# A change to a kernel

A Trainium2 kernel in raw Bass. Each change is traced through the code before it is run; then its result is given, and at the end why.

## The inputs

From the reference program:

~~~python
D_MODEL = 1024
BATCH = 1
SEQ = 1024
DEPTH = 1
DEC_BATCH = 8
DEC_SEQ = 1
PAST_LEN = 4096
PAGE_SIZE = 128
N_META = 16
SSD_HEADS = 8
SSD_HEAD_DIM = 64
SSD_WIDTH = SSD_HEADS * SSD_HEAD_DIM
SSD_GROUPS = 2
D_STATE = 64
CONV_W = 4
CONV_DIM = SSD_WIDTH + 2 * SSD_GROUPS * D_STATE
SSD_CHUNK = 128
MLA_HEADS = 8
QK_NOPE = 64
QK_ROPE = 32
QK_DIM = QK_NOPE + QK_ROPE
V_DIM = 64
MLA_WIDTH = MLA_HEADS * V_DIM
Q_LORA = 384
KV_LORA = 256
ROPE_THETA = 10000.0
Q_BLOCK = 128
ATTN_SCALE = QK_DIM ** -0.5
D_FF = -(-8 * D_MODEL // (3 * 256)) * 256
EPS = 1e-6
IN_COLS = SSD_WIDTH + CONV_DIM + SSD_HEADS + Q_LORA + KV_LORA + QK_ROPE
IN_SPLITS = (SSD_WIDTH, SSD_WIDTH + CONV_DIM, SSD_WIDTH + CONV_DIM + SSD_HEADS,
             SSD_WIDTH + CONV_DIM + SSD_HEADS + Q_LORA, IN_COLS - QK_ROPE)
kernel_name = 'hybrid_ssd_mla_meta_decoder_step'
~~~

The reference program's inputs, by name, type and shape:

~~~text
x_prompt: float32 [1, 1024, 1024]
x_sample: float32 [8, 1, 1024]
cache_kv_latent: float32 [1, 320, 128, 256]
cache_k_rope: float32 [1, 320, 128, 32]
state_conv: float32 [1, 8, 3, 768]
state_ssm: float32 [1, 8, 8, 64, 64]
page_table: int32 [8, 32]
meta_tokens: float32 [16, 1024]
attn_norm_g: float32 [1, 1024]
w_in: float32 [1, 1024, 1960]
conv_w: float32 [1, 4, 768]
conv_b: float32 [1, 768]
dt_bias: float32 [1, 8]
a_log: float32 [1, 8]
d_skip: float32 [1, 8]
ssd_norm_g: float32 [1, 512]
q_norm_g: float32 [1, 384]
w_uq: float32 [1, 384, 768]
kv_norm_g: float32 [1, 256]
w_ukv: float32 [1, 256, 1024]
q_head_g_nope: float32 [1, 64]
q_head_g_rope: float32 [1, 16]
k_head_g_nope: float32 [1, 64]
k_head_g_rope: float32 [1, 16]
mla_out_g: float32 [1, 512]
w_out: float32 [1, 1024, 1024]
ffn_norm_g: float32 [1, 1024]
w_gate: float32 [1, 1024, 2816]
w_up: float32 [1, 1024, 2816]
w_down: float32 [1, 2816, 1024]
~~~

## The kernel

This version passes the check below. Parts that the changes do not touch are left out, as marked.

~~~python
import math
from collections import namedtuple
from contextlib import ExitStack
import concourse.bass as bass
from concourse import mybir
F32 = mybir.dt.float32
F32R = mybir.dt.float32r
I32 = mybir.dt.int32
ALU = mybir.AluOpType
ACT = mybir.ActivationFunctionType
AXX = mybir.AxisListType.X
RMAX = bass.bass_isa.ReduceOp.max
# ... lines 13 to 154 left out
    S = {n: sem(n) for n in names}
# ... lines 156 to 991 left out
        def split_product(dst, hi, lo, w_hi, w_lo, name, before=None):
# ... lines 993 to 1703 left out
        self.S = {n: sem(n) for n in names}
# ... lines 1705 to 1756 left out
        S, ps, ssq, sraw, rs, steps = self.S, self.ps, self.ssq[p], self.sraw[p], self.rs, self.dve_steps
# ... lines 1758 to 1797 left out
        S, steps, row = self.S, self.dve_steps, lambda i: self.mg[:, i, :]
# ... lines 1799 to 1879 left out
    S, pool_steps, dve_steps = d.S, d.pool_steps, d.dve_steps
# ... lines 1881 to 2275 left out
    S = {x: sem(f"{x}_then_{THEN[x][0]}" if x in THEN else x) for x in names}
# ... lines 2277 to 2451 left out
            if i == 2:
                dve.wait_ge(d.stored, 32)
                keep_norms(0)
            keep_norms(i - 1)
            if i < LAST:
                residual(i)
    @block.tensor
    def _(pe):
        def turn_ssd(i):
            R = rows(i)
            rows_loaded(pe, i)
            after(pe, "mv0_ready", i)
            for k in range(4):
                ins = pe.transpose(ps[:, 0, k * P:k * P + R], ys[i % 2][0:R, k * P:(k + 1) * P], ident[0:R, 0:R])
            out(ins, "ysT_ready")
        def turn_att(i):
            R = rows(i)
            pe.wait_ge(S["at_normed"], i + 1)
            after(pe, "mv1_ready", i)
            for k in range(4):
                ins = pe.transpose(ps[:, 1, k * P:k * P + R], at[i % 2][0:R, k * P:(k + 1) * P], ident[0:R, 0:R])
            out(ins, "atT_ready")
        def turn_norms(i):
            R = rows(i)
            pe.wait_ge(S["n_ready"], i + 1)
            for j, name in enumerate(("nTa", "nTb")):
                after(pe, name + "_copied", i)
                for k in range(4):
                    ins = pe.transpose(ps[:, 6 + j, k * P:k * P + R], n[i % 2][0:R, (4 * j + k) * P:(4 * j + k + 1) * P],
                                       ident[0:R, 0:R])
                out(ins, name + "_ready")
        def between(i, k):
            if i == 0 and k == 6:
                d.max_turned(pe, NS - 1)
            if i == 1 and k == 0:
                d.max_spread(pe, NS - 1)
            if i == 1 and k == 3:
                d.weigh(pe, NS - 1, 1)
            if i == 1 and k == 5:
                d.gather_output(pe, NS - 1)
            if i == 1 and k == 7:
                d.up(pe)
            if k == (4 if i == 0 else 2) and i < LAST:
                turn_ssd(i + 1)
                turn_att(i + 1)
            if i == 2 and k == 4:
                pe.wait_ge(d.S["att_done"], 1)
                turn_norms(0)
            if i == 2 and k == 6 or i > 2 and k == 4:
                turn_norms(i - 1)
        def project(i):
            R = rows(i)
            after(pe, "h_done", i - 1)
            for k in range(KM):
                between(i, k)
                if k % 4 == 0:
                    pe.wait_ge(S["mix_lo_done"], i * 2 + k // 4 + 1)
                if i == 0:
                    weights.wait_low(pe, k)
                for c in range(2):
                    cols = slice(c * 512, (c + 1) * 512)
                    for m, w in ((mix_hi, weights.hi), (mix_hi, weights.lo), (mix_lo, weights.hi)):
                        ins = pe.matmul(ps[0:R, 2 + 2 * (i % 2) + c, :], m[i % 2][:, k, 0:R], w[:, k, cols],
                                        start=(k == 0 and w is weights.hi and m is mix_hi),
                                        stop=(k == KM - 1 and m is mix_lo))
            out(ins, "o_ready")
        turn_ssd(0)
        d.scores_back(pe, NS - 1, NG - 1)
        turn_att(0)
        for i in range(NT + 1):
            project(i)
    ctx.close()
    for i in range(2):
        S[f"x_loaded{i}"], S[f"rows_loaded{i}"] = x_loaded[i], weights.rows_loaded[i]
    return Earlier(S, pool_steps, dve_steps)
def ffn_block(nc, a, s, ps, h, nT_hi, nT_lo, up, regions, earlier):
    ctx = ExitStack()
    sem = lambda name: ctx.enter_context(nc.semaphore("f_" + name))
    KF = FF // P
    PARTS = KF // 2
# ... lines 2532 to 2539 stand in the diff
    turned = [Arena(nc, regions.w_lo.base, 8 * HK * HC), Arena(nc, regions.w_hi.base, 8 * HK * (HC + NS))]
    after_turned = turned[1].base + 4 * turned[1].size
    small = Arena(nc, after_turned, (up.halves.base - P - after_turned) // 4)
    at_h0 = Arena(nc, h_base, D)
    s_area = [Arena(nc, h_base + 4 * 5 * D, 4 * D), Arena(nc, h_base + 4 * D, 4 * D)]
    a_area = [up.halves, Arena(nc, m_base, 4 * KD * P)]
    rest = Arena(nc, m_base + 16 * KD * P, (regions.top - m_base) // 4 - 4 * KD * P)
    t_hi, t_lo, t_raw = [], [], []
    for p in range(2):
        view = turned[p].views()
        t_hi.append([view(f"f_t_hi{p}{t}", [P, HK, HC + NS * p], F32R) for t in range(4)])
        t_lo.append([view(f"f_t_lo{p}{t}", [P, HK, HC + NS * p], F32R) for t in range(4)])
        view = turned[p].views(4 * HK * (HC + NS * p))
        t_raw.append([view(f"f_t_raw{p}{t}", [P, HK, HC + NS * p]) for t in range(4)])
    a_hi, a_lo, s_hi, s_lo, s_raw = [up.hi], [up.lo], [], [], []
    a_raw = [a_area[q].views(2 * KD * P)(f"f_a_raw{q}", [P, 2, KD, P]) for q in range(2)]
    view = a_area[1].views()
    a_hi.append(view("f_a_hi1", [P, 2, KD, P], F32R))
    a_lo.append(view("f_a_lo1", [P, 2, KD, P], F32R))
    for q in range(2):
        view = s_area[q].views()
        s_hi.append(view(f"f_s_hi{q}", [P, 4, HK, P], F32R))
        s_lo.append(view(f"f_s_lo{q}", [P, 4, HK, P], F32R))
        s_raw.append(s_area[q].views(4 * HK * P)(f"f_s_raw{q}", [P, 4, HK, P]))
    view = small.views()
    s1, s2 = [[view(f"f_{n}{q}", [P, HC + NS]) for q in range(2)] for n in ("s1", "s2")]
    s3, c22 = view("f_s3", [P, HC + NS]), view("f_c22", [P, HC + NS])
    hid_s, sum_s = [view(f"f_hid_s{q}", [P, 2, CG]) for q in range(2)], view("f_sum_s", [P, 2, NS])
    acc_s = small.views()("f_acc_s", [P, 512])
    view, last = at_h0.views(), rest.views()
    ea = [view(f"f_ea{q}", [P, HC]) for q in range(2)]
    eb = [view("f_eb0", [P, HC + NS]), last("f_eb1", [P, HC + NS])]
    view = s_area[0].views()
    st_s = rest.views(HC + NS)("f_st_s", [NS, 2])
    n_s, nv_s = view("f_n_s", [NS, D]), view("f_nv_s", [P, KD, NS])
    hid_areas = Arena(nc, up.halves.base - P, up.halves.size + P // 4), Arena(nc, m_base, (regions.top - m_base) // 4)
    hid_raw = [hid_areas[q].views()(f"f_hid_raw{q}", [P, 2, COLS]) for q in range(2)]
    view = hid_areas[0].views()
    hid_lo, hid_hi = [view("f_hid_lo0", [P, 2, COLS], F32R)], [view("f_hid_hi0", [P, 2, COLS], F32R)]
    view = hid_areas[1].views()
    hid_lo.append(view("f_hid_lo1", [P, 2, COLS], F32R))
    hid_hi.append(view("f_hid_hi1", [P, 2, COLS], F32R))
    view = s_area[0].views()
    wd_raw, wd_hi = view("f_wd_raw", [P, 2, D]), [view("f_wd_hi0", [P, 2, D], F32R)]
    wd_lo = [regions.w_lo.views()("f_wd_lo0", [P, 2, D], F32R)]
    view = regions.w_hi.views()
    wd_hi.append(view("f_wd_hi1", [P, 2, D], F32R))
    wd_lo.append(view("f_wd_lo1", [P, 2, D], F32R))
    y = regions.n_hi.views()("f_y", [P, NT, D])
    h_again = regions.n_lo.views()("f_h_again", [P, NT, D])
    hs_again = at_h0.views()("f_hs_again", [NS, D])
    names = """s_by_dve s_squared s_rstd s_turned w_sums p1_ready p2_ready p3_ready p4_ready p5_ready p6_ready p7_ready
    s1_done taken tanh_a tanh_b hid_a hid_b down_ready added""".split()
    S = {x: sem(x) for x in names}
    FROM = {}
    for first, (then, count) in THEN.items():
        S[then], FROM[then] = earlier.S[first], count
    S["w_hi_done"], S["w_lo_done"] = up.hi_done, up.lo_done
    FROM["w_hi_done"] = FROM["w_lo_done"] = 2
    w_loaded = [sem(f"w_loaded{j}") for j in range(2)]
    hs_stored, hs_loaded, y_stored = sem("hs_stored"), sem("hs_loaded"), sem("y_stored")
    hid_stored = [sem(f"hid_stored{q}") for q in range(2)]
    pool_steps, dve_steps = earlier.pool_steps, earlier.dve_steps
    block = ctx.enter_context(nc.Block())
    T1, T3, T2, T4 = range(4)
    T_MADE = {T1: 3, T3: 3, T2: 5, T4: 7}
    P1, P6, P7, P5, P2, P4, P3 = range(7)
    GL, UL, GR, UR = range(4)
    T_READ = {T1: 4, T3: 5, T2: 6, T4: 7}
    def out(ins, name):
        ins.then_inc(S[name], 1)
    def wait(eng, name, n):
        eng.wait_ge(S[name], FROM.get(name, 0) + n)
    def after(eng, name, n):
        if n > 0:
            wait(eng, name, n)
    def direct(u):
        return u in DIRECT
    def nth(u):
        return sum(direct(v) == direct(u) for v in range(u))
# ... lines 2620 to 2623 left out
        before = sum(2 if direct(v) else 6 for v in range(u))
# ... lines 2625 to 2756 left out
    def _(act):
# ... lines 2758 to 2822 left out
        high_turned(0, T1)
        high_turned(0, T3)
        tanh_left(0)
        tanh_right(0)
        high_turned(0, T2)
        high_turned(0, T4)
# ... lines 2829 to 2835 left out
        for t in (T1, T3, T2, T4):
# ... lines 2837 to 2854 left out
    def _(dve):
# ... lines 2856 to 2859 left out
        def turn_sums(p, steps):
# ... lines 2861 to 2864 left out
            whole, extra = t_raw[p][T3][:, :, :], slice(HC, HC + NS)
            tt = lambda o, x, z, op: dve.tensor_tensor(out=o, in0=x, in1=z, op=op)
            for n in steps:
                if n == 1:
                    if p == 1:
                        tt(t_raw[1][T1][:, :, extra], hi(lo_k, slice(SEQ, COLS)), lo(lo_k, slice(SEQ, COLS)), ADD)
                    tt(t[T1], hi(lo_k, right), hi(lo_k, left), SUB)
                    ins = tt(whole, hi(hi_k, wide), hi(lo_k, wide), SUB)
                if n == 2:
                    tt(t[T1], t[T1], lo(lo_k, right), ADD)
                    ins = tt(whole, whole, lo(hi_k, wide), ADD)
                if n == 3:
                    tt(t[T1], t[T1], lo(lo_k, left), SUB)
                    ins = tt(whole, whole, lo(lo_k, wide), SUB)
                if n == 4:
                    ins = tt(t[T2], hi(hi_k, right), t[T1], SUB)
                if n == 5:
                    if p == 1:
                        dve.tensor_scalar(t_raw[1][T2][:, :, extra], t_raw[1][T3][:, :, extra], 1.0, None, ALU.mult)
                    ins = tt(t[T2], t[T2], lo(hi_k, right), ADD)
                if n == 6:
                    ins = tt(t[T4], hi(hi_k, left), t[T2], SUB)
                    if p == 1:
                        dve.memset(t_raw[1][T4][:, :, extra], 0.0)
                if n == 7:
                    ins = tt(t[T4], t[T4], lo(hi_k, left), ADD)
# ... lines 2891 to 2928 left out
            wait(dve, "p7_ready", nth(u) + 1)
            wait(dve, "taken", taken(u, P6))
            take(dve.tensor_tensor(out=s3[:, 0:n], in0=ps[:, bank(u, P7), 0:n], in1=s2[q][:, 0:n], op=ADD))
            wait(dve, "p5_ready", nth(u) + 1)
            wait(dve, "taken", taken(u, P7))
            dve.tensor_tensor(out=c22[:, 0:n], in0=ps[:, bank(u, P5), 0:n], in1=s3[:, 0:n], op=ADD)
            take(dve.tensor_tensor(out=s2[q][:, 0:n], in0=ps[:, bank(u, P5), 0:n], in1=s2[q][:, 0:n], op=ADD))
        def left(u):
            q = slot(u)
            wait(dve, "p2_ready", nth(u) + 1)
            take(dve.tensor_tensor(out=s1[q][:, 0:HC], in0=ps[:, bank(u, P2), 0:HC], in1=s1[q][:, 0:HC], op=ADD))
            wait(dve, "p4_ready", nth(u) + 1)
            wait(dve, "taken", taken(u, P5))
            take(dve.tensor_tensor(out=s3[:, 0:HC], in0=ps[:, bank(u, P4), 0:HC], in1=s3[:, 0:HC], op=ADD))
            wait(dve, "tanh_a", u + 1)
            dve_steps(dve, dve.scalar_tensor_tensor(out=ea[q][:, :], in0=ea[q][:, :], scalar=1.0, in1=s1[q][:, 0:HC],
                                                    op0=ADD, op1=ALU.mult))
            wait(dve, "taken", taken(u, P4))
            out(dve.scalar_tensor_tensor(out=ea[q][:, :], in0=ea[q][:, :], scalar=0.5, in1=s3[:, 0:HC],
                                         op0=ALU.mult, op1=ALU.mult), "hid_a")
        def right(u):
            q, n = slot(u), width(u)
            wait(dve, "p3_ready", nth(u) + 1)
            wait(dve, "taken", taken(u, P5))
            take(dve.tensor_tensor(out=s2[q][:, 0:n], in0=ps[:, bank(u, P3), 0:n], in1=s2[q][:, 0:n], op=ADD))
        def finish_right(u):
            q, n = slot(u), width(u)
            wait(dve, "tanh_b", u + 1)
            wait(dve, "taken", taken(u, P3))
            dve_steps(dve, dve.scalar_tensor_tensor(out=eb[q][:, 0:n], in0=eb[q][:, 0:n], scalar=1.0, in1=s2[q][:, 0:n],
                                                    op0=ADD, op1=ALU.mult))
            out(dve.scalar_tensor_tensor(out=eb[q][:, 0:n], in0=eb[q][:, 0:n], scalar=0.5, in1=c22[:, 0:n],
                                         op0=ALU.mult, op1=ALU.mult), "hid_b")
        def low_down(i):
            q = i % 2
            wait(dve, "hid_hi_done", 2 * i + 2)
            wait(dve, "hid_s_done", i + 1)
            out(dve.tensor_tensor(out=hid_lo[q][:, 1, :], in0=hid_raw[q][:, 1, :], in1=f32(hid_hi[q][:, 1, :]), op=SUB), "down_lo_dve")
            wait(dve, "p4_ready", nth(UNITS - 2) + 1)
            wait(dve, "wd_hi_done", 2 * i + 2)
            out(dve.tensor_tensor(out=wd_lo[q][:, 1, :], in0=wd_raw[:, 1, :], in1=f32(wd_hi[q][:, 1, :]), op=SUB), "down_lo_dve")
        def add(i, t):
            n, at = i * NT + t, down_bank(i * NT + t)
            rows_ = y[:, t, :].rearrange("p (c n) -> p c n", c=2)
            wait(dve, "down_ready", n + 1)
            if i == 0:
                out(dve.tensor_scalar(rows_, ps[:, at:at + 2, :], 1.0, None, ALU.mult), "added")
                return
            if i == 6 + t // 2:
                wait(dve, "h_loaded", 16 * 4)
                dve_steps(dve, dve.tensor_tensor(out=y[:, t, :], in0=h_again[:, t, :], in1=y[:, t, :], op=ADD))
            out(dve.tensor_tensor(out=rows_, in0=ps[:, at:at + 2, :], in1=rows_, op=ADD), "added")
        rows_ = h[0:NS, 0, :].rearrange("p (c n) -> p c n", c=2)
        out(dve.tensor_tensor(out=rows_, in0=ps[0:NS, 2:4, :], in1=rows_, op=ADD), "s_by_dve")
        turn_sums(0, (1, 2, 3))
        wait(dve, "s_rstd", 1)
        out(dve.tensor_scalar(n_s[:, :], h[0:NS, 0, :], st_s[:, 1:2], None, ALU.mult), "s_by_dve")
        turn_sums(0, (4, 5))
        wait(dve, "s_turned", 1)
        out(dve.tensor_tensor(out=nv_s[:, :, :], in0=ps[:, 3, 0:KD * NS].rearrange("p (k r) -> p k r", k=KD),
                              in1=bc(regions.ffn_g[:, :], NS, 2), op=ALU.mult), "s_by_dve")
        wait(dve, "s_by_dve", 3)
        dve_steps(dve, dve.tensor_scalar(nT_hi[:, :, SEQ:SEQ + NS], nv_s[:, :, :], 1.0, None, ALU.mult))
        out(dve.tensor_tensor(out=nT_lo[:, :, SEQ:SEQ + NS], in0=nv_s[:, :, :], in1=f32(nT_hi[:, :, SEQ:SEQ + NS]), op=SUB), "s_by_dve")
        turn_sums(0, (6, 7))
        products(0)
        for t, n in ((T1, 1), (T3, 2), (T2, 3), (T4, 4)):
            low_turned(0, t, n)
        products(1)
        weight_sums(2)
        wait(dve, "s_by_dve", 4)
        dve.wait_ge(up.lo_done, 2)
        turn_sums(1, (1, 2))
        products(2)
        turn_sums(1, (3,))
        products(3)
        turn_sums(1, (4, 5, 6, 7))
        wait(dve, "consts", 1)
        for u in range(4, UNITS):
            if direct(u):
# ... lines 3009 to 3015 stand in the diff
                if not direct(u - 1):
                    finish_right(u - 1)
                third_sum(u)
                if u == UNITS - 1:
                    low_down(0)
                left(u)
                right(u)
            if u % 2 == 0 and u // 2 + 1 < KF:
                weight_sums(u // 2 + 1)
        finish_right(UNITS - 1)
        for i in range(PARTS):
            if i == PARTS - 1:
                wait(dve, "sample_down", PARTS)
                out(dve.tensor_scalar(acc_s[:, :], ps[:, 2, :], 1.0, None, ALU.mult), "acc_done")
            for t in range(NT):
                add(i, t)
                if t == 5 and i + 1 < PARTS:
                    low_down(i + 1)
                if i == PARTS - 1 and t == 2:
                    wait(dve, "sample_ready", 1)
                    dve.wait_ge(hs_loaded, 16)
                    rows_ = hs_again[:, :].rearrange("p (c n) -> p c n", c=2)
                    out(dve.tensor_tensor(out=rows_, in0=ps[0:NS, 2:4, :], in1=rows_, op=ADD), "sample_done")
    @block.tensor
    def _(pe):
        def reuse(u, j):
            n = places.index((u, j))
            if n >= 8:
                wait(pe, *freed(*places[n - 8]))
        def rows_split(u, j):
            f = u // 2
            if f == 0:
                pe.wait_ge(up.lo_done, j + 1)
            elif f == 1:
                wait(pe, "w_lo_done", 1 + j)
            else:
                wait(pe, "w_lo_done", split_before(f) + (1, 4)[j])
        def group(u, at):
            q, j, cols = (u // 2) % 2, at % 2, halves(u % 2)[0 if at < GR else 2]
            n = HC if at < GR else width(u)
            rows_split(u, j)
            reuse(u, at)
            for k in range(KD):
                for m, (w, x) in enumerate(((a_hi, nT_hi), (a_hi, nT_lo), (a_lo, nT_hi))):
                    ins = pe.matmul(ps[:, bank(u, at), 0:n], w[q][:, j, k, :], x[:, k, cols],
                                    start=(k == 0 and m == 0), stop=(k == KD - 1 and m == 2))
            out(ins, ("gate_ready", "up_ready")[j])
        def turn_samples():
            wait(pe, "s_by_dve", 2)
            for k in range(KD):
                ins = pe.transpose(ps[:, 3, k * NS:(k + 1) * NS], n_s[:, k * P:(k + 1) * P], regions.ident[0:NS, 0:NS])
            out(ins, "s_turned")
        def product(name, at, n, w_hi, w_lo, x_hi, x_lo):
            for k in range(HK):
                for j, (w, x) in enumerate(((w_hi, x_hi), (w_hi, x_lo), (w_lo, x_hi))):
                    ins = pe.matmul(ps[:, at, 0:n], w(k), x(k), start=(k == 0 and j == 0), stop=(k == HK - 1 and j == 2))
            out(ins, name)
        def weight(u, j, d):
            q = (u // 2) % 2
            return (lambda k: a_hi[q][:, j, HK * d + k, :]), (lambda k: a_lo[q][:, j, HK * d + k, :])
        def weight_sum(u, j):
            q = (u // 2) % 2
            return (lambda k: s_hi[q][:, j, k, :]), (lambda k: s_lo[q][:, j, k, :])
        def block_of(u, d, c):
            cols = halves(u % 2)[c]
            return (lambda k: nT_hi[:, HK * d + k, cols]), (lambda k: nT_lo[:, HK * d + k, cols])
        def turned_sum(u, t, n):
            p = u % 2
            return (lambda k: t_hi[p][t][:, k, 0:n]), (lambda k: t_lo[p][t][:, k, 0:n])
        def weights_split(u, n):
            if u % 2 == 0:
                wait(pe, "w_lo_done", split_before(u // 2) + n)
        def turned_split(u, n):
            if u in FIRST:
                wait(pe, "t_lo_dve", 4 * (u % 2) + n)
        def p1(u):
            weights_split(u, 1)
            reuse(u, P1)
            product("p1_ready", bank(u, P1), HC, *weight(u, 0, 0), *block_of(u, 0, 0))
        def p6(u):
# ... lines 3096 to 3098 left out
            product("p6_ready", bank(u, P6), width(u), *weight_sum(u, 1), *turned_sum(u, T2, width(u)))
        def p7(u):
            weights_split(u, 3)
            reuse(u, P7)
            product("p7_ready", bank(u, P7), width(u), *weight_sum(u, 2), *turned_sum(u, T3, width(u)))
        def p5(u):
            reuse(u, P5)
            product("p5_ready", bank(u, P5), width(u), *weight_sum(u, 0), *turned_sum(u, T1, width(u)))
# ... lines 3107 to 3109 left out
        def p4(u):
# ... lines 3111 to 3113 left out
            product("p4_ready", bank(u, P4), HC, *weight(u, 1, 1), *turned_sum(u, T4, HC))
# ... lines 3115 to 3236 left out
~~~

## The check

Each version is built for the chip and then run in the instruction-level simulator with its race detector on. The run must end, and the outputs must be finite and agree with the reference within bounds. A version can fail by a data race, a semaphore race, a deadlock, NaN or inf, wrong values, a read of memory that it has not written, or a refusal by the build. The simulator fills memory that was never written with NaN and refuses most reads of bytes that still belong to an earlier tile. The race detector takes semaphore waits and drains, with what follows from them, as order. Queue order serves between TensorE's matmuls and transposes, except in the row-tile case below; on another engine it does not order a compute instruction's write after an earlier compute instruction's read, whatever the distance. It also counts as data races, when nothing orders them, two engines on one PSUM bank and 32-partition quadrant, reads included; two matmuls from different row tiles of one tiling mode into one bank and quadrant; and two Pool instructions in which different Q7 cores both read or both write the same 16 partitions, the cores being counted from each operand's start partition. A wait on an engine's compute instruction covers its earlier compute instructions. Most reads of SBUF or PSUM bytes last written under another tensor's name are refused, padding included.

## Change 1, to the kernel above

~~~diff
--- before.py
+++ after.py
@@ -2532,8 +2532,8 @@
     COLS = SEQ + NS
     HK, HC, CG = KD // 2, SEQ // 4, 32
     UNITS = 2 * KF
-    DIRECT = (0, 1, 2, 3, 5, 7)
-    FIRST = [4, 9]
+    DIRECT = (0, 1, 2, 3, 5)
+    FIRST = [4, 7]
     f32 = lambda t: t.bitcast(F32)
     h_base = up.halves.base + 4 * up.halves.size
     m_base = h_base + 4 * (NT + 1) * D
@@ -3009,7 +3009,7 @@
                 if not direct(u - 1):
                     finish_right(u - 1)
                 products(u)
-                for t, n in {5: ((T1, 1), (T3, 2)), 7: ((T2, 3), (T4, 4))}[u]:
+                for t, n in ((T1, 1), (T3, 2), (T2, 3), (T4, 4)):
                     low_turned(1, t, n)
             else:
                 second_sum(u)
~~~

### Trace

1. Hunk 1 removes unit 7 from `DIRECT`, so `direct`, `nth`, `before`, `places`, banks and `taken` counts change from unit 7 on. `FIRST` becomes `[4, 7]`, which moves PE's `t_lo_dve` waits for odd units. Hunk 2 has DVE make all four `t_lo[1]` tiles at u = 5, rather than T1, T3 at 5 and T2, T4 at 7.

2. Sizes: `D_FF` = 2816, so `KF` = 22, `UNITS` = 44, `PARTS` = 11. In the loop `range(4, UNITS)` only u = 5 is now direct. The old dictionary lookup at 7 is gone together with the only unit that needed it, so no key is missing.

3. Are all `t_lo[1]` tiles made before unit 7 reads them? `turned_split` runs `if u in FIRST: wait(pe, "t_lo_dve", 4 * (u % 2) + n)`. Unit 4 asks for n, up to 4. Unit 7 asks for 4 + n, up to 8. DVE supplies four for p = 0 after `products(0)` and four for p = 1 at u = 5, in order T1, T3, T2, T4 with n = 1 to 4. The total of 8 is reached before DVE turns to unit 6. Had `FIRST` stayed at 9, unit 7 would have lacked the wait; it was moved.

4. Do the raw sums exist by then? `turn_sums(1, (1, 2))`, `(3,)` and `(4, 5, 6, 7)` are issued before the loop, at `products(2)` and `products(3)`. The raw views start where the four hi tiles end, which is where the lo tiles start, so each lo tile is written in place once its hi is made. T2 and T4 raw are complete at step 7, before u = 5. No later printed DVE line reads them raw.

5. Width: unit 7 is odd, so its T1, T3 and T2 products use HC + NS = 256 + NS columns. The `p == 1` lines fill the extras: T1 at n = 1, T3 through `wide`, T2 at n = 5 from T3, and T4 by memset. Unit 9 used the same tiles, so unit 7 finds every column written.

6. Could `low_turned(1, T2, 3)` at u = 5 block forever on ACT's high half? The old code already needed T1 and T3 at u = 5. ACT has the printed loop `for t in (T1, T3, T2, T4):` after the p = 0 halves; its body and what surrounds it are left out. If the body makes the p = 1 highs back to back, T2 and T4 follow T3 without needing later units. An ACT wait on unit 5 would also be met, because `products(5)` precedes the low halves. Only a T2 placed after unit 6's tanh would close a cycle, and no printed line shows that.

7. DVE order near the change: at u = 5 come `finish_right(4)`, `products(5)`, four lows. At u = 6, `direct(5)` skips `finish_right`, as intended. At u = 7, `if not direct(u - 1): finish_right(u - 1)` should appear in the else branch, now closing unit 6 there instead of in the direct branch. Unit 8 then closes 7. The third line of the printed loop tail and the regular pair 8, 9 have this same form, so no tanh result is dropped.

8. Counts: nondirect units take six banks (P6, P7, P5, P2, P4, P3), matching `before`, which adds 6. For unit 7 `nth` becomes 2 (units 4 and 6 before it), so `p7_ready` is awaited at 3; unit 8 waits at 4. PE increments once per product, giving the same numbers. Direct groups are numbered 0 to 4 for gate and up. `reuse` uses `places[n - 8]` with `freed`, whose bodies are left out but take units through the same predicates.

9. Weight sums: unit 7 now reads `s_hi[1]` and `s_lo[1]` of f = 3. `weights_split` waits only for even u; unit 6 is nondirect and waits for that same f = 3 earlier on the PE queue, so its waits cover unit 7. `weight_sums(3)` is issued at u = 4. Does f = 5 overwrite too early? It is issued at u = 8 on DVE, after DVE has awaited all of unit 7's products through `left(7)` and `right(7)`. ACT's overwrite of `s_hi[1]` has an unprinted wait, which already had to serve regular pairs such as f = 4 before f = 6.

10. Operands and space do not change: no new tensor, semaphore or instruction kind. The riskiest access is PE's first read of `t_lo[1][T2]` in unit 7, closed by `turned_split` with 4 + n against DVE's eight increments. The remaining risk is ACT's unprinted placement of the p = 1 highs, and release counts for f = 3. Printed lines are consistent, so a pass is forecast.

Verdict before the run: it passes the check (chance of passing: 82 in 100).

### Result

The version passed the check.

## Why change 1 passed

A near version failed with a data race:

~~~text
RaceCondition: Single-core race (core 0)
READ(f_t_lo12_19172) without proper synchronization with prior op WRITE(f_t_lo12_19172) which is DVE instruction #1593, but this READ is only synchronized with DVE instructions through #1590.
Prior Instruction I-20767 : DVE TensorTensor wait:S[m_mv0_ready_then_t_hi_done]>=16 out=[dt.float32r@f_t_lo12_19172_set:[[1056, 128], [1, 1056]]] in=[dt.float32@f_t_raw12_19176_set:[[1056, 128], [1, 1056]], dt.float32@f_t_hi12_19168_set:[[1056, 128], [1, 1056]]] op=AluOpType.subtract  update:S[m_mix_hi_done_then_t_lo_dve]++1
[cut]
~~~

From that version to this one:

~~~diff
--- before.py
+++ after.py
@@ -2534,5 +2534,5 @@
     UNITS = 2 * KF
     DIRECT = (0, 1, 2, 3, 5)
-    FIRST = [4, 9]
+    FIRST = [4, 7]
     f32 = lambda t: t.bitcast(F32)
     h_base = up.halves.base + 4 * up.halves.size
~~~

`DIRECT = (0, 1, 2, 3, 5)` makes unit 7, not 9, the first odd unit to multiply by the turned tiles. PE waits for their low halves only in `if u in FIRST: wait(pe, "t_lo_dve", 4 * (u % 2) + n)`, so `FIRST = [4, 7]` keeps this right. DVE makes T1, T3, T2, T4 at u = 5, increments 5 to 8 above the `FROM` offset.

The near version keeps `FIRST = [4, 9]`. Its message names the DVE write of `f_t_lo12`: p = 1, and index 2 is T2 in `T1, T3, T2, T4 = range(4)`. The read is synchronized only through DVE #1590, while the write is #1593. The three missing instructions fit T1, T3 and T2 if they are consecutive. The message does not name the reader; likely it is unit 7's `p6`, the first product using T2. The printed calls of `p7` and `p5` have no `turned_split`, so they likely lean on the one in the left-out part of `p6`.

In the kernel before the change unit 7 was direct and 9 matched. The deciding rule, a cross-engine read must be ordered after the write, here by a semaphore wait that reaches it, fits the message, and the Trainium skill's big-picture page says engines are ordered only through semaphores. The near version on a chip: not run.

The trace in hindsight. The forecast was right. Step 3 decided it, and its line "Had `FIRST` stayed at 9, unit 7 would have lacked the wait" is what the near version's run shows. Step 8 is false in "nondirect units take six banks": `P1, P6, P7, P5, P2, P4, P3 = range(7)` gives seven products, P1 omitted; the 6 in `before` fits DVE's `taken` increments. Its `nth` counts, 2 for unit 7 and 3 for unit 8, recount correctly. Steps 6 and 9 rested on left-out ACT lines and step 8 on the left-out `freed`. The pass settles for the simulator that the ACT order does not deadlock and that the release counts hold there. Step 10's wait relies on `turned_split` calls that are not printed.

To carry over. When a change moves which loop unit first reads a shared tile, check that the list gating the consumer's semaphore waits names that unit, and that the producer's increments reach the awaited count before anything the producer waits for from it.
